# A change to a kernel

A Trainium2 kernel in raw Bass. Each change is traced through the code before it is run; then its result is given, and at the end why.

## The inputs

From the reference program:

~~~python
D_MODEL = 1024
BATCH = 1
SEQ = 256
DEPTH = 2
N_A_LAYERS = DEPTH // 2
N_B_LAYERS = DEPTH - N_A_LAYERS
D_FF = 2816
A_HEADS = 8
A_KEY_DIM = 128
A_VAL_DIM = D_MODEL // A_HEADS
A_FORGET_DIM = A_HEADS * A_KEY_DIM
A_VAL_WIDTH = A_HEADS * A_VAL_DIM
A_IN_WIDTH = 2 * A_FORGET_DIM + 2 * A_VAL_WIDTH
A_CHUNK = 64
B_WINDOWS = (128, 512, 2048)
B_DILATIONS = (1, 4, 16)
B_GROUPS = 3
B_HEADS = 16
B_HEAD_DIM = D_MODEL // B_HEADS
B_QKV_WIDTH = B_GROUPS * B_HEADS * B_HEAD_DIM
B_BLOCK = 128
NUM_BUCKETS = 32
MAX_DISTANCE = 2048
EPS = 1e-6
N_A_LAYERS_2 = DEPTH // 2
N_B_LAYERS_2 = DEPTH - N_A_LAYERS_2
HEAD_DIM = 64
SB_HEADS = D_MODEL // HEAD_DIM
SWA_Q_HEADS = D_MODEL // HEAD_DIM
SWA_KV_HEADS = 4
SWA_GROUP = SWA_Q_HEADS // SWA_KV_HEADS
WINDOW = 128
Q_BLOCK = 128
ROPE_THETA = 10000.0
RMS_EPS = 1e-6
FFN_RES_SCALE = 0.5
_drawn_inputs = setup_inputs
def setup_inputs(seed=0):
    out = dict(first_inputs(seed))
    for name, value in second_inputs(seed + 1).items():
        if name != "x":
            out[name + "_2"] = value
    return out
def setup_inputs(seed=0):
    import zlib
    import numpy as np
    out = dict(_drawn_inputs(seed))
    spreads = {}
    factors = {'k_gain': 3.381,
     'b_q_gain': 3.607,
     'ffn1_norm_2': 6.31,
     'mix_norm_2': 4.928,
     'ffn2_norm_2': 7.312,
     'kv_norm_2': 8.0,
     'swa_sinks_2': 166.074,
     'final_norm_2': 23.987}
    for name, (base, spread) in spreads.items():
        noise = np.random.default_rng([zlib.crc32(name.encode()), seed]).standard_normal(out[name].shape)
        drawn = base * np.exp(spread * noise) if base else spread * noise
        out[name] = __import__('jax').numpy.asarray(drawn.astype(out[name].dtype))
    for name, factor in factors.items():
        out[name] = (out[name] * factor).astype(out[name].dtype)
    return out
~~~

## The kernel

This version passes the check below. Parts that the changes do not touch are left out, as marked.

~~~python
from contextlib import ExitStack
import numpy as np
import concourse.bass as bass
from concourse import mybir
ALU = mybir.AluOpType
ACT = mybir.ActivationFunctionType
AX = mybir.AxisListType
F32 = mybir.dt.float32
F32R = mybir.dt.float32r
I32 = mybir.dt.int32
P = 128
T = 256
# ... lines 13 to 15 left out
FC = FF // P
# ... lines 17 to 23 left out
HEADS = 16
HD = 64
GROUPS = 3
# ... lines 27 to 31 left out
SWAPPED = 1
A_HEADS = 8
LEVELS = 8
KV_HEADS = 4
# ... lines 36 to 60 left out
        at, width = CONST_AT[name]
# ... lines 62 to 100 left out
def build_program(nc, io, upto=None):
    ctx = ExitStack()
    def sb(name, shape, dt=F32, stack=ctx):
        return stack.enter_context(nc.sbuf_tensor(name, shape, dt))
    def sem(name):
        return ctx.enter_context(nc.semaphore(name))
# ... lines 107 to 132 left out
    GAIN = {}
    rows = 0
# ... lines 135 to 173 left out
    ROW = 3 * P
    REPEAT = P // HEADS
# ... lines 176 to 215 left out
        at, width = CONST_AT[name]
# ... lines 217 to 219 left out
    region = ExitStack()
# ... lines 221 to 229 left out
    kdup = sb("kdup", [P, KV_HEADS, T], F32, region)
# ... lines 231 to 240 left out
    ps = ctx.enter_context(nc.psum_tensor("ps", [P, 8, 2 * T], F32))
# ... lines 242 to 244 left out
    BANK_LAST = 3
# ... lines 246 to 254 left out
    evac_done = sem("evac_done")
# ... lines 256 to 311 left out
    def bank_of(fill):
        return ps[:, fill % 2, :]
    def pair(ap):
        return ap.rearrange("p (c t) -> p c t", c=2)
    def r_of(e):
        return r[:, e % 2:e % 2 + 1, :].broadcast_to([P, 2, T])
# ... lines 318 to 327 left out
    before = dict(zip(order[1:], order))
    slot0 = lambda n: (n, n // 2, n % 2, kinds[n])
    FIRST_ROWS = GAIN["kv_norm"]
    LATE_LOADS = len(GAIN) - 1 + 5
    region = ExitStack()
# ... lines 333 to 364 left out
    HG_SCORES = 3
# ... lines 366 to 380 left out
    def hg_cols(hd):
        return slice(T * (hd % 2), T * (hd % 2 + 1))
# ... lines 383 to 388 left out
    region = ExitStack()
# ... lines 390 to 392 left out
    dl_v = sb("dl_v", [P, 2, GROUPS, T // P, 4 * HD], F32, region)
# ... lines 394 to 410 left out
        sem(n) for n in ("dl_scored", "dl_biased", "dl_neg", "dl_exp", "dl_rd", "dl_sc0", "dl_sc1")]
# ... lines 412 to 417 left out
    DL_OUT = 6
# ... lines 419 to 435 left out
    def dl_blocks(ap, keys):
        at0 = 0 if keys == T else GROUPS * T
        return ap[:, at0:at0 + GROUPS * keys].rearrange("p (g k) -> p g k", g=GROUPS)
    dl_ps = ps[:, DL_BANK:DL_BANK + 3, :].rearrange("p b n -> p (b n)")[:, 0:3 * GROUPS * P]
    def dl_scores(keys):
        at0 = 0 if keys == T else T
        return ps[:, DL_BANK:DL_BANK + GROUPS, at0:at0 + keys]
    def dl_rows(a, g):
# ... lines 444 to 450 stand in the diff
    sk_sp = sb("sk_sp", [P, 6 * T], F32, region)
    sk_w = sb("sk_w", [P, 4, 6 * T], F32, region)
    sk_oT = [sb(f"sk_oT{n}", [P, KC, T], F32R, region) for n in range(2)]
    sk_mask = sb("sk_mask", [P, P], F32R, region)
    sk_ident = sb("sk_ident", [P, P], F32R, region)
    region.close()
# ... lines 457 to 463 stand in the diff
    SK_TICKS = SK_SLOTS + NPAIR
    SK_BANK, SK_OUT = 2, 6
    sk_all = ps[:, SK_BANK:SK_BANK + 4, :].rearrange("p b n -> p (b n)")[:, T:7 * T]
    def sk_first(ap, odd):
        return ap[:, T + 2 * T * odd:3 * T + 2 * T * odd].rearrange("p (a t) -> p a t", a=2)
    def sk_second(ap, odd):
        return ap[:, 5 * T * odd:5 * T * odd + T].rearrange("p (a t) -> p a t", a=2)
# ... lines 471 to 477 left out
    kv_rot, kv_cos, kv_sin, kv_sum, kv_dup, kv_dupd = [
        sem(n) for n in ("kv_rot", "kv_cos", "kv_sin", "kv_sum", "kv_dup", "kv_dupd")]
    KV_ROT, KV_DUP = 6, 5
    def rope_of(which):
        return rope[:, which:which + 1, :].broadcast_to([P, 2, T])
# ... lines 483 to 489 stand in the diff
    sw_max, sw_nmax, sw_sum, sw_sink, sw_den, sw_rcp = [
        sb(n, [P, 2, 2, 4], F32, region) for n in ("sw_max", "sw_nmax", "sw_sum", "sw_sink", "sw_den", "sw_rcp")]
    sw_oT = [sb(f"sw_oT{n}", [P, KC, T], F32R, region) for n in range(2)]
# ... lines 493 to 505 stand in the diff
    sw_turn = ps[:, SW_BANK:SW_BANK + 3, :].rearrange("p b n -> p (b n)")
    def sw_keys0(ap, a):
        return ap[:, T * a:T * (a + 1)]
    def sw_keys1(ap, a):
        return ap[:, 4 * T + P * a:4 * T + P * (a + 1)]
# ... lines 511 to 514 left out
    def _(sp):
# ... lines 516 to 536 left out
        def twos(name, col, skip=0, count=None):
            st = {**stages[name], "base": stages[name]["base"] + 2 * skip}
            w, first = col
            take = columns(w)
            with sp.Fori(0, (count or st["count"]) // 2) as i:
                for j in range(2):
                    load(*at(st, i, j), "k8", take(2 * W2 * i + (first + W2 * j)))
# ... lines 544 to 551 left out
        def two_units(name, sources):
            st = stages[name]
            per = len(sources)
            with sp.Fori(0, HEADS // 8) as v:
                for j, (w, first) in enumerate(2 * sources):
                    load(*at(st, per * v + j // 2, j % 2), "k8", columns(w)(2 * W2 * v + (first + W2 * (j // per))))
        def units(name, sources):
            st = stages[name]
            per = len(sources)
            with sp.Fori(0, HEADS // 4) as u:
                for j, (w, first) in enumerate(sources):
                    load(*at(st, per // 2 * u + j // 2, j % 2), "k8", columns(w)(W2 * u + first))
# ... lines 564 to 588 left out
    def _(pe):
        pe.sem_inc(slot_done, 2)
        pe.sem_inc(first_half_done, 2)
        def products(n, n2, par, kind, hi, lo, fill, bank, wait_x=None, mid=None):
            pe.wait_ge(evac_done, fill + 1)
            k = 0
            total = sum(chunks for _, _, chunks in HALVES[kind])
            for half, (_, _, chunks) in enumerate(HALVES[kind]):
                pe.wait_ge(lo_done, 2 * n + half + 5)
                for k in range(k, k + chunks):
                    if wait_x:
                        pe.wait_ge(wait_x[0], wait_x[1] + k + 1)
                    for m in range(2):
                        out = ps[:, bank, T * m:T * (m + 1)]
                        w = slice(W2 * k + P * m, W2 * k + P * (m + 1))
                        nc.tensor.matmul(out, whi[:, par, w], hi[:, k, :], start=k == 0 and m == 0, stop=False)
                        nc.tensor.matmul(out, whi[:, par, w], lo[:, k, :], start=False, stop=False)
                        mm = nc.tensor.matmul(out, wlo[:, par, w], hi[:, k, :], start=False, stop=k == total - 1 and m == 1)
                k += 1
                if half == 0:
                    mm.then_inc(first_half_done, 1)
                    if mid:
                        mid()
            mm.then_inc(slot_done, 1)
        def value_products(n, n2, par, kind, hi, lo, fill, bank, mid=None):
            pe.wait_ge(evac_done, fill + 1)
            k = 0
            total = sum(chunks for _, _, chunks in HALVES[kind])
            for half, (_, _, chunks) in enumerate(HALVES[kind]):
                pe.wait_ge(lo_done, 2 * n + half + 5)
                for k in range(k, k + chunks):
                    for tt in range(T // P):
                        out, tok = ps[:, bank, W2 * tt:W2 * (tt + 1)], slice(P * tt, P * (tt + 1))
                        w = slice(W2 * k, W2 * (k + 1))
                        nc.tensor.matmul(out, hi[:, k, tok], whi[:, par, w], start=k == 0 and tt == 0, stop=False)
                        nc.tensor.matmul(out, hi[:, k, tok], wlo[:, par, w], start=False, stop=False)
                        mm = nc.tensor.matmul(out, lo[:, k, tok], whi[:, par, w], start=False, stop=k == total - 1 and tt == 1)
                k += 1
                if half == 0:
                    mm.then_inc(first_half_done, 1)
                    if mid:
                        mid()
            mm.then_inc(slot_done, 1)
        def wide_products(n, n2, par, kind, moving, fill, bank, waits, first=True, last=True, chunk0=0, mid=None):
            if first:
                pe.wait_ge(evac_done, fill + 1)
            k = 0
            total = sum(chunks for _, _, chunks in HALVES[kind])
            for half, (_, _, chunks) in enumerate(HALVES[kind]):
                pe.wait_ge(lo_done, 2 * n + half + 5)
                for k in range(k, k + chunks):
# ... lines 640 to 642 left out
                    for m in range(2):
# ... lines 644 to 646 left out
                        mm = nc.tensor.matmul(out[:, 0:T], wlo[:, par, w], both[:, 0:T], start=False, stop=last and k == total - 1)
                k += 1
                if half == 0:
                    mm.then_inc(first_half_done, 1)
                    if mid:
                        mid()
            mm.then_inc(slot_done, 1)
# ... lines 654 to 657 left out
        def ffn(f):
# ... lines 659 to 668 left out
            with pe.Fori(0, NPAIR // 2) as i:
                for m in range(2):
                    for j in range(2):
# ... lines 672 to 674 left out
                        wide_products(*at(st, 2 * i + m, j), "k11", hT, st["fill"] + m + 2 * i, DOWN_BANKS[m], waits,
                                      first=j == 0, last=j == 1, chunk0=FC // 2 * j)
        def out_slot(name, m, oT, o_base, mid):
# ... lines 678 to 684 left out
            if m == 0:
                pe.wait_ge(evac_done, st["fill"] + 2)
            for half in range(2):
# ... lines 688 to 690 left out
                if m < NPAIR - 1:
                    for c in range(KC):
                        mm = chunk(k, c)
                    if half == 0:
                        mm.then_inc(first_half_done, 1)
                        mid()
            if m == NPAIR - 1:
                mid()
                for c in range(KC):
# ... lines 700 to 702 left out
                    mm = chunk(2 * m + 1, c)
                    if c % 2 and c < KC - 1:
                        mm.then_inc(out_ready, 1)
            mm.then_inc(slot_done, 1)
        def hgrn():
# ... lines 708 to 711 left out
            def late(t):
# ... lines 713 to 719 left out
                for hd in hg_heads(t, 4):
# ... lines 721 to 723 left out
                    pe.wait_ge(evac_done, st["fill"] + 3 * (hd // 2) + 2 + 3)
# ... lines 725 to 732 left out
                for hd in hg_heads(t, 3):
                    par, first = hd // 2 % 2, T * (hd % 2)
# ... lines 735 to 739 left out
                    for half in range(2):
                        tok = slice(P * half, P * (half + 1))
                        for level in range(LEVELS - 1):
                            at0 = P * level + P // 2 * half
                            nc.tensor.matmul(hg_all[:, at0:at0 + P // 2], hg_E[:, hd % 2, level, tok], hg_half(hg_E[:, hd % 2, level, tok], level, 1),
                                             start=True, stop=True)
                        own = slice(first + P * half, first + P * (half + 1))
# ... lines 747 to 750 left out
            for t in range(HG_TICKS):
# ... lines 752 to 762 left out
                if t == 0:
# ... lines 764 to 770 left out
                    for g in range(GROUPS):
                        mm = nc.tensor.matmul(ps[:, HG_SCORES + g, 0:ROW], rbx8[:, P * g:P * (g + 1)], onehot[:, ROW * g:ROW * (g + 1)],
                                              start=True, stop=True)
                    mm.then_inc(bias_made, 1)
                late(t)
        def dil():
            st, e, ek = stages["dil"], reads["dil"], reads["dil"] - 1
            def steps(point):
# ... lines 779 to 788 left out
                for two in dl_due(point, DL_PV):
                    u, c = divmod(two, 2)
                    pe.wait_ge(dl_PTd, 2 * two + 2)
                    pe.wait_ge(evac_done, st["fill"] + DL_UNIT * u + DL_UNIT - 1 + 3)
                    if c == 0 and u:
                        pe.wait_ge(o_ready, 8 + 2 * u)
                    for g in range(GROUPS):
                        for tile in range(2):
                            for odd in range(2):
                                v = dl_v[:, u % 2, g, tile, HD * (2 * c + odd):HD * (2 * c + odd + 1)]
                                at0, n = (T * g, T) if tile == 0 else (GROUPS * T + P * g, P)
                                mm = nc.tensor.matmul(ps[HD * odd:HD * (odd + 1), DL_OUT, T * (c + 1) - n:T * (c + 1)], v,
                                                      dl_PT[:, odd, at0:at0 + n], start=g == 0 and tile == 0 and c == 0,
                                                      stop=g == GROUPS - 1 and tile == 1, tile_position=(0, HD * odd), skip_group_check=True)
                    mm.then_inc(dl_pv, 1)
# ... lines 804 to 816 left out
                for hd in dl_due(point, DL_SCORES):
                    u, a = divmod(hd, 4)
# ... lines 819 to 823 left out
                    first = T * (a // 2)
                    for groups in ((0, SWAPPED), (2,)):
                        for tile, keys in ((1, T), (0, P)):
                            for g in groups:
                                rows = dl_rows(a, g)
                                mm = nc.tensor.matmul(dl_scores(keys)[:, g, :], dl_q[rows, g, first + P * tile:first + P * (tile + 1)],
                                                      dl_k[rows, u % 2, g, first:first + keys], start=True, stop=True,
                                                      tile_position=(rows.start, 0))
                    mm.then_inc(dl_scored, 1)
# ... lines 833 to 850 left out
        def stick():
            st, e = stages["stick"], reads["stick"]
            def early(t):
                for u in sk_sums_at(t):
                    pe.wait_ge(sk_spd, u + 1)
                    for odd in range(2):
                        nc.tensor.matmul(sk_second(sk_all, odd), const("neg_suffix"), sk_second(sk_sp, odd),
                                         start=False, stop=True, skip_group_check=True)
                        nc.tensor.matmul(sk_first(sk_all, odd), const("neg_suffix"), sk_first(sk_sp, odd),
                                         start=False, stop=False, skip_group_check=True)
                        mm = nc.tensor.matmul(sk_first(sk_all, odd)[:, :, P:T], const("neg_ones"), sk_second(sk_sp, odd),
                                              start=False, stop=True, skip_group_check=True)
                    mm.then_inc(sk_sum, 1)
            def late(t):
                for u in sk_scores_at(t):
                    pe.wait_ge(evac_done, st["fill"] + 2 * u + 1 + 3)
                    if u:
                        pe.wait_ge(sk_wr, u)
# ... lines 869 to 880 stand in the diff
                    mm.then_inc(sk_z, 1)
                for u in sk_values_at(t):
                    pe.wait_ge(sk_wr, u + 1)
                    pe.wait_ge(evac_done, st["fill"] + SK_QK + u + 3)
                    if u:
                        pe.wait_ge(o_ready, 16 + 2 * u)
                    for c in range(2):
                        for tile, weights in enumerate((sk_first, sk_second)):
                            for odd in range(2):
                                w = weights(sk_w[:, u, :], odd)[:, c, :]
                                mm = nc.tensor.matmul(ps[HD * odd:HD * (odd + 1), SK_OUT, T * c + P * tile:T * (c + 1)],
                                                      sk_v[:, u % 2, tile, HD * (2 * c + odd):HD * (2 * c + odd + 1)], w,
                                                      start=c == 0 and tile == 0, stop=tile == 1, tile_position=(0, HD * odd),
                                                      skip_group_check=True)
                    mm.then_inc(sk_pv, 1)
# ... lines 896 to 909 left out
        def swa_kv():
# ... lines 911 to 917 left out
            pe.wait_ge(evac_done, st["fill"] + 3)
# ... lines 919 to 924 left out
        def swa():
            st, e = stages["swa"], reads["swa"]
            def early(t):
                for u in sw_at(t, 1):
                    pe.wait_ge(evac_done, st["fill"] + u + 3)
# ... lines 930 to 934 left out
                for u in sw_at(t, 3):
                    pe.wait_ge(sw_sc0, u + 1)
                    pe.wait_ge(sw_sc1, u + 1)
# ... lines 938 to 943 left out
                    tr.then_inc(sw_turned, 1)
            def late(t):
                for u in sw_at(t, 3):
                    pe.wait_ge(sw_PTd, u + 1)
# ... lines 948 to 950 left out
                    for c in range(2):
                        for tile, probs in enumerate((sw_keys0, sw_keys1)):
                            for odd in range(2):
                                mm = nc.tensor.matmul(ps[HD * odd:HD * (odd + 1), SW_OUT, T * c + P * tile:T * (c + 1)],
                                                      v2[:, tile, HD * u:HD * (u + 1)], probs(sw_PT, 2 * c + odd),
                                                      start=c == 0 and tile == 0, stop=tile == 1, tile_position=(0, HD * odd),
                                                      skip_group_check=True)
                    mm.then_inc(sw_pv, 1)
                for u in sw_at(t, 1):
                    pe.wait_ge(sw_qr, u + 1)
                    if u > 1:
# ... lines 962 to 972 stand in the diff
            for t in range(SW_TICKS):
                if t < SW_UNITS:
                    n = st["base"] + t
                    products(n, n // 2, n % 2, "k8", xg_hi, xg_lo, st["fill"] + t, t % 2,
                             wait_x=(xg_ready, g_before[e]) if t == 0 else None, mid=lambda: early(t))
# ... lines 978 to 1013 left out
        for t in range(T // P):
            for c in range(2):
                mm = nc.tensor.matmul(ps[:, BANK_LAST, t:t + 1], acc[:, T * c + P * t:T * c + P * (t + 1)], ones[:, 0:1],
                                      start=c == 0, stop=c == 1)
        mm.then_inc(ss_ready, 1)
    @block.scalar
    def _(act):
        own = CONST_AT["blk64"][0]
        act.dma_start(cst[:, 0:own], io["consts"][:, 0:own]).then_inc(const_in, 16)
        rows = lambda name, n: bass.AP(io[name].tensor, 0, [[P, n], [1, P]])
        act.dma_start(rows_in[0:FIRST_ROWS, :], rows("norm_gain", FIRST_ROWS)).then_inc(rows_arrived, 16)
# ... lines 1025 to 1034 left out
        def high_x(e, m, fill):
            act.wait_ge(evac_done, fill + 3)
# ... lines 1037 to 1055 left out
        def ffn(f):
            st = stages[f"up{f}"]
            def body(i):
                p = FPAIRS * f + i
                split_high(*ahead_of(st, i, 0), (0,))
                first = isinstance(i, int) and i == 0
                act.wait_ge(slot_done, at(st, i, 0)[0] + 3)
                act.wait_ge(gr_done, p + 1)
                nc.scalar.activation(pair(gate[:, :]), wide(UP_BANKS[0], 0), ACT.Copy).then_inc(gate_copied, 1)
                split_high(*ahead_of(st, i, 0), (1,))
                if first:
# ... lines 1067 to 1076 left out
                nc.scalar.activation(pair(h[:, :]), wide(UP_BANKS[1], 0), ACT.Copy).then_inc(h_copied, 1)
                split_high(*ahead_of(st, i, 1), (1,))
                act.wait_ge(h_made, p + 1)
                nc.scalar.activation(hidden(i, 0), pair(h[:, :]), ACT.Copy).then_inc(hhi_done, 1)
# ... lines 1081 to 1092 left out
        def hgrn():
# ... lines 1094 to 1119 left out
            def store_bias(g, quarter):
                rows = REPEAT // 2
                act.dma_start(bass.AP(bias_dram.tensor, HEADS * P * ROW * g + rows * ROW * quarter, [[4 * rows * ROW, P], [ROW, rows], [1, ROW]]),
                              bias_rows[:, g:g + 1, :].broadcast_to([P, rows, ROW])).then_inc(bias_stored, 16)
            at_mask = CONST_AT["hg_mask"][0]
            act.dma_start(hg_mask[:, :, :].rearrange("p l t -> p (l t)"), io["consts"][:, at_mask:at_mask + (LEVELS - 1) * P]).then_inc(hg_mask_in, 16)
            for t in range(HG_TICKS):
# ... lines 1127 to 1132 left out
                if t < HG_SLOTS:
# ... lines 1134 to 1142 left out
                    if j != 2:
                        act.wait_ge(evac_done, st["fill"] + t + 3)
# ... lines 1145 to 1187 left out
        def dil():
# ... lines 1189 to 1192 left out
            def steps(point):
                slot = dl_projected(point)
                if slot is not None and not dl_slot(slot)[2]:
# ... lines 1196 to 1199 left out
                    nc.scalar.activation(dl_rr[:, :], ps[:, BANK_SUM, :], ACT.Ln, scale=1.0 / HD, bias=eps[:, :]).then_inc(dl_ln, 1)
# ... lines 1201 to 1221 left out
            def squared(t):
                n = dl_qk_number(t)
                act.wait_ge(evac_done, st["fill"] + t + 3)
# ... lines 1225 to 1246 left out
        def stick():
            st = stages["stick"]
            def early(t):
                for u in sk_sums_at(t):
                    act.wait_ge(sk_sum, u + 1)
                    nc.scalar.activation(sk_w[:, u, :], sk_all, ACT.Exp).then_inc(sk_wr, 1)
            def late(t):
                for u in sk_scores_at(t):
# ... lines 1255 to 1257 left out
                    nc.scalar.activation(sk_e[:, :], sk_all, ACT.Abs).then_inc(sk_abs, 1)
# ... lines 1259 to 1278 left out
        def swa_kv():
# ... lines 1280 to 1290 left out
            nc.scalar.activation(flat(kdup[:, :, :]), ps[:, KV_DUP:KV_DUP + 2, :].rearrange("p b n -> p (b n)"), ACT.Copy).then_inc(kv_dupd, 1)
        def swa():
            st = stages["swa"]
            def early(t):
                for u in sw_at(t, 3):
                    act.wait_ge(sw_turned, u + 1)
# ... lines 1297 to 1332 left out
        for name in GAIN:
            if name != "norm_gain":
                n = int(np.prod(io[name].shape)) // P
                first = GAIN[name] - FIRST_ROWS
# ... lines 1337 to 1339 left out
        for n, name in enumerate(("k_gain", "b_q_gain")):
            src = bass.AP(io[name].tensor, 0, [[HD, GROUPS], [0, 2], [1, HD]])
            first = 2 * A_HEADS + 1 + GROUPS * n
# ... lines 1343 to 1366 left out
    def _(dve):
        dve.sem_inc(lo_done, 4)
        dve.sem_inc(evac_done, 2)
# ... lines 1370 to 1377 left out
        def update_x(e, m, source, scale):
# ... lines 1379 to 1382 left out
            op.then_inc(evac_done, 1)
# ... lines 1384 to 1392 left out
        def norm(e, between=None, cols=T, bank=BANK_SUM):
            dve.wait_ge(ss_ready, e + 1)
            nc.vector.tensor_scalar(ms[:, 0:cols], ps[:, bank, 0:cols], 1.0 / D, EPS, ALU.mult, ALU.add).then_inc(ms_ready, 1)
# ... lines 1396 to 1402 left out
            nc.vector.scalar_tensor_tensor(r[:, e % 2, 0:cols], newton[:, 1, 0:cols], 1.5, r0[:, 0:cols], ALU.add, ALU.mult).then_inc(r_ready, 1)
# ... lines 1404 to 1409 left out
        def scaled(out, fill, e, factor=None):
            if factor is None:
                op = nc.vector.tensor_tensor(pair(out), pair(bank_of(fill)), r_of(e), ALU.mult)
            else:
                op = nc.vector.scalar_tensor_tensor(pair(out), pair(bank_of(fill)), factor, r_of(e), ALU.mult, ALU.mult)
            op.then_inc(evac_done, 1)
# ... lines 1416 to 1423 left out
        def scaled_values(out, fill):
            for tt in range(T // P):
                op = nc.vector.tensor_scalar(out[:, tt, :], bank_of(fill)[:, W2 * tt:W2 * (tt + 1)], r_col[:, tt:tt + 1], None, ALU.mult)
            op.then_inc(evac_done, 1)
        def ffn(f):
            st, e = stages[f"up{f}"], reads[f"up{f}"]
            def body(i):
                p = FPAIRS * f + i
                first = isinstance(i, int) and i == 0
                split_low(*ahead_of(st, i, 0), (0,))
                dve.wait_ge(gate_copied, p + 1)
                nc.vector.tensor_tensor(pair(gate[:, :]), wide(UP_BANKS[0], 1), pair(gate[:, :]), ALU.add).then_inc(evac_done, 1)
# ... lines 1436 to 1438 left out
                dve.wait_ge(evac_done, st["fill"] + 2 * i + 3)
                nc.vector.tensor_tensor(pair(gate[:, :]), pair(gate[:, :]), r_of(e), ALU.mult).then_inc(gate_made, 1)
# ... lines 1441 to 1443 left out
                nc.vector.tensor_scalar(gate_e[:, :], gate_e[:, :], EXP_MAX, 1.0, ALU.min, ALU.add).then_inc(gate_den, 1)
                split_low(*ahead_of(st, i, 1), (0,))
                dve.wait_ge(h_copied, p + 1)
                nc.vector.tensor_tensor(pair(h[:, :]), wide(UP_BANKS[1], 1), pair(h[:, :]), ALU.add).then_inc(evac_done, 1)
                dve.wait_ge(gs_done, p + 1)
                dve.wait_ge(evac_done, st["fill"] + 2 * i + 4)
# ... lines 1450 to 1453 left out
            for m in range(NPAIR):
                split_low(*ahead_of(st, m, 0))
                dve.wait_ge(slot_done, at(st, m, 1)[0] + 3)
                nc.vector.scalar_tensor_tensor(pair(xpair(m)), wide(DOWN_BANKS[m % 2], 1), 0.5, pair(xpair(m)), ALU.mult, ALU.add).then_inc(half_added, 1)
                dve.wait_ge(half_added, NPAIR * f + m + 1)
                nc.vector.scalar_tensor_tensor(pair(xpair(m)), wide(DOWN_BANKS[m % 2], 0), 0.5, pair(xpair(m)), ALU.mult, ALU.add).then_inc(evac_done, 1)
# ... lines 1460 to 1475 left out
        def hgrn():
            st, e = stages["hgrn"], reads["hgrn"]
            def sigmoid_one(n, tile):
                dve.wait_ge(hg_e, n)
                nc.vector.tensor_scalar(tile, tile, EXP_MAX, 1.0, ALU.min, ALU.add).then_inc(hg_d, 1)
# ... lines 1481 to 1529 left out
            for t in range(HG_TICKS):
                if t < HG_SLOTS:
                    u, j = hg_slot(t)
                    n = st["base"] + t
                    if t == 1:
                        dve.wait_ge(lb_exp, 1)
                        nc.vector.tensor_tensor(lbt[:, 2, :], lbt[:, 0, :], lbt[:, 1, :], ALU.add).then_inc(lb_ready, 1)
# ... lines 1537 to 1545 left out
                    if j == 2:
                        dve.wait_ge(hg_s, 3 * u + 2)
                        for a in range(2):
                            hd, cols = 2 * u + a, slice(T * a, T * (a + 1))
                            nc.vector.tensor_scalar(hg_exp[1][:, cols], hg_exp[1][:, cols], oml[:, hd:hd + 1], lb[:, hd:hd + 1],
                                                    ALU.mult, ALU.add).then_inc(hg_f, 1)
                    if t % 3 == 0 and 0 < t <= HG_QFI:
# ... lines 1553 to 1556 left out
                        for a in range(2):
                            cols = slice(T * a, T * (a + 1))
                            nc.vector.tensor_tensor_scan(hg_c[:, cols], ones[:, 0:1].broadcast_to([P, T]),
                                                         hg_exp[1][:, cols], 0.0, ALU.mult, ALU.add).then_inc(hg_cum, 1)
                        for a in range(2):
# ... lines 1562 to 1564 left out
                            nc.vector.scalar_tensor_tensor(hg_ck[:, cols], hg_exp[2][:, cols], ln_oml[:, hd:hd + 1], hg_c[:, cols],
                                                           ALU.subtract, ALU.add).then_inc(hg_ckd, 1)
# ... lines 1567 to 1577 left out
                    else:
                        scaled(hg_raw[(0, 1, None, u % 2)[j]][:, :], st["fill"] + t, e)
# ... lines 1580 to 1605 left out
        def dil():
            st, e, ek = stages["dil"], reads["dil"], reads["dil"] - 1
            def steps(point):
# ... lines 1609 to 1624 left out
                for two in dl_due(point, DL_PV):
                    u, c = divmod(two, 2)
# ... lines 1627 to 1636 left out
                for hd in dl_due(point, DL_SCORES):
# ... lines 1638 to 1642 left out
                    for tile, keys in ((1, T), (0, P)):
                        nc.vector.tensor_tensor_reduce(dl_blocks(S, keys), dl_scores(keys), dl_bias[:, hd % 2, :, T - keys:T],
                                                       1.0, -3.0e38, ALU.add, ALU.max, dl_max[:, hd % 2, tile:tile + 1]).then_inc(dl_biased, 1)
                    dve.wait_ge(dl_biased, 2 * hd + 2)
                    nc.vector.tensor_scalar(dl_nmax[:, hd % 2, :], dl_max[:, hd % 2, :], -1.0, None, ALU.mult).then_inc(dl_neg, 1)
            nc.vector.tensor_scalar(q_gain[:, :], aux[:, HG_NORM + 1 + GROUPS:HG_NORM + 1 + 2 * GROUPS], HD ** -0.5, None, ALU.mult).then_inc(q_gain_ready, 1)
# ... lines 1649 to 1651 left out
            for t in range(DL_TICKS):
                steps(2 * t)
                if t < DL_SLOTS:
# ... lines 1655 to 1661 left out
                    else:
# ... lines 1663 to 1665 left out
                        scaled(dl_t[:, t % 2, :], st["fill"] + t, ek if j % 2 else e)
# ... lines 1667 to 1677 left out
        def stick():
            st, e = stages["stick"], reads["stick"]
            def late(t):
                for u in sk_scores_at(t):
                    dve.wait_ge(sk_ln, u + 1)
                    if u:
                        dve.wait_ge(sk_sum, u)
                    nc.vector.scalar_tensor_tensor(sk_sp[:, :], sk_all, 0.0, sk_e[:, :], ALU.max, ALU.add).then_inc(sk_spd, 1)
                for u in sk_values_at(t):
                    dve.wait_ge(sk_ohi, u + 1)
                    nc.vector.tensor_tensor(flat(sk_oT[1][:, 2 * u:2 * u + 2, :]), ps[:, SK_OUT, :],
# ... lines 1689 to 1695 stand in the diff
                    out_slot("stick_out", t - SK_SLOTS)
                    late(t)
                    continue
                dve.wait_ge(slot_done, n + 3)
                if t < SK_QK:
                    u = t // 2
# ... lines 1702 to 1712 stand in the diff
                    u = t - SK_QK
                    if u > 1:
                        dve.wait_ge(sk_pv, u - 1)
                    scaled_values(sk_v[:, u % 2, :, :], st["fill"] + t)
                split_low(n + 2, (n + 2) // 2, n % 2, kinds[n + 2], (0, 1) if t else (1,))
                late(t)
        def swa_kv():
# ... lines 1720 to 1722 left out
            for j in range(2):
                dve.wait_ge(slot_done, st["base"] + j + 3)
                if j == 0:
                    scaled(kv_t[:, :], st["fill"], e)
# ... lines 1727 to 1732 left out
            nc.vector.tensor_tensor(pair(kv_s[:, :]), pair(ps[:, KV_ROT, :]), rope_of(1), ALU.mult).then_inc(kv_sin, 1)
            dve.wait_ge(kv_cos, 1)
            dve.wait_ge(kv_sin, 1)
            nc.vector.tensor_tensor(kv_c[:, :], kv_c[:, :], kv_s[:, :], ALU.add).then_inc(kv_sum, 1)
            split_low(*ahead_of(st, 0, 1))
        def swa():
            st, e = stages["swa"], reads["swa"]
            def early(t):
                for u in sw_at(t, 1):
                    dve.wait_ge(sw_rot, u + 1)
                    if u:
                        dve.wait_ge(sw_qr, u)
                    nc.vector.tensor_tensor(pair(sw_s[:, :]), pair(ps[:, SW_OUT, :]), rope_of(1), ALU.mult).then_inc(sw_sin, 1)
                    dve.wait_ge(sw_cos, u + 1)
# ... lines 1747 to 1756 stand in the diff
                    nc.vector.tensor_tensor(flat(sw_oT[1][:, 2 * u:2 * u + 2, :]), ps[:, SW_OUT, :],
                                            flat(sw_oT[0][:, 2 * u:2 * u + 2, :]).bitcast(F32), ALU.subtract).then_inc(o_ready, 2)
                for u in sw_at(t, 1):
                    dve.wait_ge(sw_scored, u + 1)
                    if u > 1:
                        dve.wait_ge(sw_turned, u - 1)
                    for a in range(4):
                        for tile in range(2):
                            keys = T if tile else P
                            nc.vector.tensor_tensor_reduce(sw_biased(u, a, tile), sw_scores(a, tile), swa_mask[:, T - keys:T], 1.0,
                                                           sinks[:, 4 * u + a:4 * u + a + 1], ALU.add, ALU.max,
# ... lines 1768 to 1771 left out
                    nc.vector.tensor_tensor(sw_sink[:, u % 2, :, :], sw_nmax[:, u % 2, :, :],
                                            sinks[:, 4 * u:4 * u + 4].unsqueeze(1).broadcast_to([P, 2, 4]), ALU.add).then_inc(sw_dm, 1)
            def last(t):
                for u in sw_at(t, 2):
                    dve.wait_ge(sw_snk, u + 1)
                    dve.wait_ge(sw_exp, 8 * u + 8)
                    nc.vector.tensor_tensor(sw_den[:, u % 2, :, :], sw_sum[:, u % 2, :, :], sw_sink[:, u % 2, :, :], ALU.add).then_inc(sw_dn, 1)
                    dve.wait_ge(sw_dn, u + 1)
                    nc.vector.reciprocal(sw_rcp[:, u % 2, :, :], sw_den[:, u % 2, :, :]).then_inc(sw_rd, 1)
                    dve.wait_ge(sw_rd, u + 1)
# ... lines 1782 to 1788 stand in the diff
                if t < SW_UNITS:
                    dve.wait_ge(slot_done, st["base"] + t + 3)
                    if t > 1:
                        dve.wait_ge(sw_rot, t - 1)
                        dve.wait_ge(sw_cos, t - 1)
                    scaled(sw_t[:, t % 2, :], st["fill"] + t, e, HD ** -0.5)
# ... lines 1795 to 1836 left out
    def _(pool):
        pool.sem_inc(gr_done, 1)
        pool.sem_inc(hT_ready, 1)
        def add_squares(e, m):
            pool.wait_ge(acc_done, NPAIR * e + m)
            pool.wait_ge(sq_done, (NPAIR - 1) * e + m)
            nc.gpsimd.tensor_tensor(acc[:, :], acc[:, :], squares_of[m][:, :], ALU.add).then_inc(acc_done, 1)
        def ffn(f):
            st, e = stages[f"up{f}"], reads[f"up{f}"]
            pool.wait_ge(r_ready, e + 1)
            with pool.Fori(0, FPAIRS) as i:
                p = FPAIRS * f + i
                pool.wait_ge(gate_made, p + 1)
                nc.gpsimd.tensor_tensor(pair(gate_r[:, :]), pair(gate[:, :]), r_of(e), ALU.mult).then_inc(gr_done, 1)
# ... lines 1851 to 1854 left out
                nc.gpsimd.tensor_tensor(hidden(i, 1), pair(h[:, :]), hidden(i, 0).bitcast(F32), ALU.subtract).then_inc(hT_ready, 1)
# ... lines 1856 to 1860 left out
        def hgrn():
            nc.gpsimd.memset(hg_P[:, :, :], 0.0).then_inc(hg_zero, 1)
            for t in range(HG_TICKS):
# ... lines 1864 to 1880 left out
                for hd in hg_heads(t, 0):
# ... lines 1882 to 1885 left out
                    for level in range(LEVELS):
                        b = 1 << level
                        first, second = hg_half(c, level, 0), hg_half(c, level, 1)
                        middle = first[:, :, b - 1:b].broadcast_to([P, T // (2 * b), b])
# ... lines 1890 to 1898 left out
        def dil():
            st = stages["dil"]
            for point in range(2 * DL_TICKS):
                for hd in dl_due(point, DL_SCALE):
                    pool.wait_ge(dl_rd, hd + 1)
                    own = dl_S[:, hd % 2, GROUPS * T:]
# ... lines 1905 to 1911 stand in the diff
            pool.wait_ge(evac_done, st["fill"] + 3)
            pool.wait_ge(kv_rope_in, 32)
# ... lines 1914 to 1920 stand in the diff
                    if u > 1:
                        pool.wait_ge(sw_qr, u - 1)
                    nc.gpsimd.tensor_tensor(pair(sw_c[:, u % 2, :]), pair(sw_t[:, u % 2, :]), rope_of(0), ALU.mult).then_inc(sw_cos, 1)
                if u:
                    pool.wait_ge(sw_rd, u)
                    own = sw_S[:, (u - 1) % 2, 4 * T:6 * T].rearrange("p (a k) -> p a k", a=4)
                    nc.gpsimd.tensor_tensor(own, own, sw_rcp[:, (u - 1) % 2, 0, :].unsqueeze(2).broadcast_to([P, 4, P]), ALU.mult).then_inc(sw_sc0, 1)
# ... lines 1928 to 1950 left out
def swapped_heads(w):
    w = np.array(w)
    at0 = SWAPPED * HEADS * HD
    group = w[..., at0:at0 + HEADS * HD]
    w[..., at0:at0 + HEADS * HD] = group.reshape(*group.shape[:-1], HEADS // 2, 2, HD)[..., ::-1, :].reshape(group.shape)
    return w
def kernel(**inputs):
# ... lines 1958 to 1964 left out
    io = {name: nc.dram_tensor(f"in_{name}", a.shape, F32, kind="ExternalInput").ap() for name, a in arrays.items()}
    io["out"] = nc.dram_tensor("out", (1, T, D), F32, kind="ExternalOutput").ap()
# ... lines 1967 to 1969 left out
~~~

## The check

Each version is built for the chip and then run in the instruction-level simulator with its race detector on. The run must end, and the outputs must be finite and agree with the reference within bounds. A version can fail by a data race, a semaphore race, a deadlock, NaN or inf, wrong values, a read of memory that it has not written, or a refusal by the build. The simulator fills memory that was never written with NaN and refuses most reads of bytes that still belong to an earlier tile.

## Change 1, to the kernel above

~~~diff
--- before.py
+++ after.py
@@ -444,7 +444,7 @@
         odd = (a + (g == SWAPPED)) % 2
         return slice(HD * odd, HD * (odd + 1))
     region = ExitStack()
-    sk_q = sb("sk_q", [P, 2, 2, 2 * T], F32, region)
+    sk_q = sb("sk_q", [P, 2, 2 * T], F32, region)
     sk_k = sb("sk_k", [P, 2, 2 * T], F32, region)
     sk_v = sb("sk_v", [P, 2, T // P, 4 * HD], F32, region)
     sk_e = sb("sk_e", [P, 6 * T], F32, region)
@@ -457,7 +457,6 @@
     sk_const = sem("sk_const")
     sk_z, sk_abs, sk_ex, sk_ln, sk_spd, sk_sum, sk_wr = [sem(n) for n in ("sk_z", "sk_abs", "sk_ex", "sk_ln", "sk_spd", "sk_sum", "sk_wr")]
     sk_pv, sk_ohi = [sem(n) for n in ("sk_pv", "sk_ohi")]
-    sk_zero = sem("sk_zero")
     SK_UNITS = HEADS // 4
     SK_QK = 2 * SK_UNITS
     SK_SLOTS = SK_QK + SK_UNITS
@@ -483,7 +482,7 @@
     region = ExitStack()
     sw_t = sb("sw_t", [P, 2, 2 * T], F32, region)
     sw_c = sb("sw_c", [P, 2, 2 * T], F32, region)
-    sw_q = sb("sw_q", [P, 2, 2, 2 * T], F32, region)
+    sw_q = sb("sw_q", [P, 2, 2 * T], F32, region)
     sw_s = sb("sw_s", [P, 2 * T], F32, region)
     sw_S = sb("sw_S", [P, 2, 6 * T], F32, region)
     sw_PT = sb("sw_PT", [P, 6 * T], F32, region)
@@ -493,13 +492,14 @@
     region.close()
     sw_rot, sw_cos, sw_sin, sw_qr, sw_scored, sw_masked, sw_neg, sw_dm, sw_exp, sw_snk = [
         sem(n) for n in ("sw_rot", "sw_cos", "sw_sin", "sw_qr", "sw_scored", "sw_masked", "sw_neg", "sw_dm", "sw_exp", "sw_snk")]
-    sw_dn, sw_rd, sw_sc0, sw_sc1, sw_turned, sw_PTd, sw_pv, sw_ohi, sw_zero = [
-        sem(n) for n in ("sw_dn", "sw_rd", "sw_sc0", "sw_sc1", "sw_turned", "sw_PTd", "sw_pv", "sw_ohi", "sw_zero")]
+    sw_dn, sw_rd, sw_sc0, sw_sc1, sw_turned, sw_PTd, sw_pv, sw_ohi = [
+        sem(n) for n in ("sw_dn", "sw_rd", "sw_sc0", "sw_sc1", "sw_turned", "sw_PTd", "sw_pv", "sw_ohi")]
     SW_UNITS = HEADS // 4
     SW_TICKS = SW_UNITS + NPAIR
     SW_BANK, SW_OUT = 3, 7
     def sw_scores(a, tile):
-        return ps[:, SW_BANK + a // 2, T * (a % 2):T * (a % 2 + 1)] if tile else ps[:, SW_BANK + 2, P * a:P * (a + 1)]
+        c, odd = divmod(a, 2)
+        return ps[:, SW_BANK + odd, T * c:T * (c + 1)] if tile else ps[:, SW_BANK + 2, P * a:P * (a + 1)]
     def sw_biased(u, a, tile):
         S = sw_S[:, u % 2, :]
         return S[:, T * a:T * (a + 1)] if tile else S[:, 4 * T + P * a:4 * T + P * (a + 1)]
@@ -869,12 +869,12 @@
                     mask = sk_mask[:, :].unsqueeze(1).broadcast_to([P, 2, P])
                     pe.wait_ge(sk_const, 2)
                     for c in range(2):
-                        for odd in range(2):
-                            q, first = sk_q[:, u % 2, odd, T * c:T * (c + 1)], T * c
-                            nc.tensor.matmul(sk_first(sk_all, odd)[:, c, :], sk_k[:, u % 2, first:first + P], q,
-                                             start=c == 0, stop=False, skip_group_check=True)
-                            nc.tensor.matmul(sk_second(sk_all, odd)[:, c, :], sk_k[:, u % 2, first + P:first + T], q[:, P:T],
-                                             start=c == 0, stop=False, skip_group_check=True)
+                        for scores, at0 in ((sk_first, 0), (sk_second, P)):
+                            for odd in range(2):
+                                rows, first = slice(HD * odd, HD * (odd + 1)), T * c + at0
+                                nc.tensor.matmul(scores(sk_all, odd)[:, c, :], sk_k[rows, u % 2, first:first + P],
+                                                 sk_q[rows, u % 2, first:T * (c + 1)], start=c == 0, stop=False,
+                                                 tile_position=(rows.start, 0), skip_group_check=True)
                     for odd in range(2):
                         for out in (sk_first(sk_all, odd)[:, :, 0:P], sk_second(sk_all, odd)):
                             mm = nc.tensor.matmul(out, sk_ident[:, :], mask, start=False, stop=True, skip_group_check=True)
@@ -962,11 +962,12 @@
                         pe.wait_ge(sw_PTd, u - 1)
                     if u:
                         pe.wait_ge(sw_masked, 8 * u)
-                    for a in range(4):
-                        for tile, keys in ((1, T), (0, P)):
-                            first = T * (a // 2) + P * tile
-                            mm = nc.tensor.matmul(sw_scores(a, tile), sw_q[:, u % 2, a % 2, first:first + P], kdup[:, u, 0:keys],
-                                                  start=True, stop=True)
+                    for a, tile in ((0, 0), (1, 1), (2, 0), (3, 1), (0, 1), (1, 0), (2, 1), (3, 0)):
+                        c, odd = divmod(a, 2)
+                        rows, first = slice(HD * odd, HD * (odd + 1)), T * c + P * tile
+                        keys = T if tile else P
+                        mm = nc.tensor.matmul(sw_scores(a, tile), sw_q[rows, u % 2, first:first + P], kdup[rows, u, 0:keys],
+                                              start=True, stop=True, tile_position=(rows.start, 0))
                     mm.then_inc(sw_scored, 1)
             pe.wait_ge(kv_dupd, 1)
             pe.wait_ge(evac_done, stages["swa_kv"]["fill"] + 1 + 3)
@@ -1689,7 +1690,6 @@
                                             flat(sk_oT[0][:, 2 * u:2 * u + 2, :]).bitcast(F32), ALU.subtract).then_inc(o_ready, 2)
             stage_norm("stick", lambda: split_low(*ahead_of(st, 0, 0), (0,)))
             norm_columns(2, e)
-            dve.wait_ge(sk_zero, 1)
             for t in range(SK_TICKS):
                 n = st["base"] + t
                 if t >= SK_SLOTS:
@@ -1702,11 +1702,7 @@
                     if u > 1:
                         dve.wait_ge(sk_z, u - 1)
                     if t % 2 == 0:
-                        for odd in range(2):
-                            rows = slice(HD * odd, HD * (odd + 1))
-                            op = nc.vector.scalar_tensor_tensor(pair(sk_q[rows, u % 2, odd, :]), pair(bank_of(st["fill"] + t)[rows, :]), HD ** -0.5,
-                                                                r_of(e)[rows, :, :], ALU.mult, ALU.mult)
-                        op.then_inc(evac_done, 1)
+                        scaled(sk_q[:, u % 2, :], st["fill"] + t, e, HD ** -0.5)
                     else:
                         scaled(sk_k[:, u % 2, :], st["fill"] + t, e)
                 else:
@@ -1747,10 +1743,7 @@
                     dve.wait_ge(sw_sin, u + 1)
                     if u > 1:
                         dve.wait_ge(sw_scored, u - 1)
-                    for odd in range(2):
-                        rows = slice(HD * odd, HD * (odd + 1))
-                        op = nc.vector.tensor_tensor(sw_q[rows, u % 2, odd, :], sw_c[rows, u % 2, :], sw_s[rows, :], ALU.add)
-                    op.then_inc(sw_qr, 1)
+                    nc.vector.tensor_tensor(sw_q[:, u % 2, :], sw_c[:, u % 2, :], sw_s[:, :], ALU.add).then_inc(sw_qr, 1)
             def late(t):
                 for u in sw_at(t, 3):
                     dve.wait_ge(sw_ohi, u + 1)
@@ -1782,7 +1775,6 @@
                     own = sw_S[:, u % 2, 0:4 * T].rearrange("p (a k) -> p a k", a=4)
                     nc.vector.tensor_tensor(own, own, sw_rcp[:, u % 2, 1, :].unsqueeze(2).broadcast_to([P, 4, T]), ALU.mult).then_inc(sw_sc1, 1)
             stage_norm("swa", lambda: split_low(*ahead_of(st, 0, 0), (0,)))
-            dve.wait_ge(sw_zero, 1)
             for t in range(SW_TICKS):
                 early(t)
                 last(t)
@@ -1905,7 +1897,6 @@
                     nc.gpsimd.tensor_tensor(own, own, dl_rcp[:, hd % 2, 0:1].broadcast_to([P, GROUPS * P]), ALU.mult).then_inc(dl_sc0, 1)
             out_stage("dil_out")
         def stick():
-            nc.gpsimd.memset(sk_q[:, :, :, :], 0.0).then_inc(sk_zero, 1)
             out_stage("stick_out")
         def swa_kv():
             st = stages["swa_kv"]
@@ -1914,7 +1905,6 @@
             nc.gpsimd.tensor_tensor(pair(kv_c[:, :]), pair(kv_t[:, :]), rope_of(0), ALU.mult).then_inc(kv_cos, 1)
         def swa():
             st = stages["swa"]
-            nc.gpsimd.memset(sw_q[:, :, :, :], 0.0).then_inc(sw_zero, 1)
             for u in range(SW_UNITS + 1):
                 if u < SW_UNITS:
                     pool.wait_ge(evac_done, st["fill"] + u + 3)
~~~

### Trace

1. Hunks in order.
- `sk_q` goes from `[P, 2, 2, 2*T]` to `[P, 2, 2*T]`, 8192 to 4096 bytes a partition; later tensors of that region move down 4096.
- Semaphore `sk_zero` goes.
- `sw_q` shrinks the same way; `sw_s`, `sw_S`, `sw_PT` and the later ones move down.
- `sw_zero` goes; `sw_scores` with `tile` set now gives bank 3+odd, columns T*c.
- PE stick scores: K=64 row tiles at (0,0) and (64,0), new loop order.
- PE swa scores: the same, with an explicit list of eight pairs.
- DVE: `sk_zero` wait removed; `sk_q` written by one `scaled`; `sw_q` by one add; `sw_zero` wait removed.
- Pool: both memsets removed.

2. Are the stick products the same numbers? Previously `sk_q[:, u%2, odd, ...]` had the other 64 rows zero, so the K=128 sum equalled the sum over rows 64*odd to 64*odd+63. Now `sk_k[rows, ...]` and `sk_q[rows, ...]` take exactly those rows.
For c=1 and `sk_first`: first=256, keys 256:384, queries 256:512, N=256, and the output `[:, 1, :]` is 256 wide. For `sk_second`: first=384, keys 384:512, queries 384:512, N=128, and the output is 128 wide. These equal the old `q[:, P:T]` and `first + P:first + T`. Values and shapes agree.

3. Which banks do the two stick row tiles write? `sk_all` starts at column T of bank 2, and a bank is 2T. `sk_first(.,0)` covers absolute 2T..4T, bank 3; `sk_first(.,1)` covers 4T..6T, bank 4. `sk_second(.,0)` covers T..2T, bank 2; `sk_second(.,1)` covers 6T..7T, bank 5. So the row tile at 0 owns banks 2 and 3, the tile at 64 owns banks 4 and 5. The Trainium skill's PSUM page warns that different row tiles may not access one bank at the same time; here none share one.

4. Accumulation bits in stick: in each bank c=0 carries `start=True`, M=128 covers all quadrants, and c=1 in the same bank finds cleared bits and overwrites. One start per bank per unit remains. The mask matmuls then add with `start=False`, and each lies on columns already written.
Could a K=128 mask matmul overlap a row tile still writing its bank? The first mask goes to bank 3. The last score write there is followed by writes to banks 4, 2 and 5, and the mask product needs all the row groups that both tiles occupy. TensorE starts and completes matmuls in program order by the skill. This closes.

5. `sk_q` writer: `scaled(sk_q[:, u % 2, :], st["fill"] + t, e, HD ** -0.5)` does the same multiply over 128 partitions and increments `evac_done` once, as the old last `op` did. Reuse of the buffer is covered by `dve.wait_ge(sk_z, u - 1)`: at u=2 it waits for 1, that is unit 0's last matmul, after both row tiles' reads in PE order. PE waits `evac_done` at fill+2u+1+3, which covers both q (t=2u) and k (t=2u+1) with the initial 2. No unwritten byte is read: all 128 partitions by 512 columns are written.

6. The swa values: `sw_q[rows, u % 2, first:first + P]` with first = T*c + P*tile equals the old first, since c = a//2. `kdup[rows, u, 0:keys]` takes the half where the old q was nonzero. All eight (a, tile) pairs appear once: tile 0 for a=0,2,1,3; tile 1 for a=1,3,0,2. Output widths are 256 for tile 1 and 128 for tile 0, matching keys.

7. The readers of the moved scores: DVE uses `sw_scores(a, tile)` in its `tensor_tensor_reduce`, so bank placement follows the function. `sw_biased` in SBUF is unchanged. Tile-1 regions: a=0 bank 3 cols 0:256, a=2 bank 3 cols 256:512, a=1 and a=3 bank 4. Disjoint. Each matmul stands alone with `start=True`, so clearing a neighbour's bits costs nothing.

8. Do the two row tiles meet in bank 5 in swa? The sequence by row tile and bank is: 0/b5, 64/b4, 0/b5, 64/b4, 0/b3, 64/b5, 0/b3, 64/b5. Bank 5 is used by both tiles. The last write of tile 0 there is the third (N=128). The first by tile 64 is the sixth. Between them the fourth runs on the sixth's own rows with N=256 and cannot start before the third. By the skill's TensorE page matmuls keep program order in start and end, so the third ends no later than the fourth; the sixth needs the fourth's rows. The third has therefore left bank 5 by then. Neighbouring entries always have different banks: b5/b4, b4/b5, b4/b3, b3/b5. Across units, the next 0/b5 is behind `pe.wait_ge(sw_masked, 8 * u)`, which follows DVE's read of all eight outputs. This closes, on a timing argument rather than a semaphore, so some doubt stays.

9. Transposes in `sw_turn` use all of banks 3 to 5. Scores of u wait `sw_PTd` ≥ u-1, units 0 to u-2. The turn issued early in tick u+1 is unit u-2, so it has been evacuated before the scores. The reassignment within banks 3 and 4 does not alter that. The reverse, a turn over unread scores: at tick t early turns unit t-3, scores of unit t-2 came at tick t-1, and `pe.wait_ge(sw_sc1, u + 1)` alone names unit t-3. Lines around it are left out, but the set of three banks is unchanged, so the change does not touch the case.

10. `sw_q` writer: one add of `sw_c`, `sw_s` over 128 partitions, after `sw_cos` ≥ u+1 and `sw_sin` ≥ u+1, all three operands starting at partition 0; legal for VectorE. `sw_qr` is still incremented once per unit, so Pool's `sw_qr, u - 1` and DVE's `sw_qr, u` keep their counts. WAR on `sw_q` is `sw_scored, u - 1`.

11. Removed waits: did `sk_zero` order something else? It placed DVE after Pool's work of `dil_out`. DVE still runs `stage_norm("stick", ...)` first, whose `norm` waits `ss_ready`, fed by Pool's `add_squares`, so Pool's dil reads precede. `sw_zero` placed DVE after Pool's `kv_cos`; PE's `kv_dupd` wait stands before the swa slots, and DVE writes `sw_t` only after `slot_done`. The printed Pool code never waits on either semaphore.

12. Moved addresses: `sk_k` to `sk_w` and `sw_s` to `sw_PT` are first written after the new stage's first slots, behind the norm. `sk_mask` and `sk_ident` move 4096 bytes lower; their writers (behind `sk_const`) are left out, so which dil bytes they now cover cannot be formed. That is a residual risk, not a finding. Space only shrinks.

13. Operand legality: stationary and moving start at the same partition, 0 or 64, equal to `tile_position` row; outputs start at partition 0, column 0. The dil scores have the same form, and the TensorE page's position rule is met.

14. Weighing: no printed line fails. The riskiest new access is bank 5 shared by two row tiles in swa, closed by the list `(2, 0), (3, 1), (0, 1), (1, 0)`, which puts a longer matmul of the second tile between. The remaining doubts are that timing closure and the unseen `sk_mask` writer. The forecast is a pass.

Verdict before the run: it passes the check (chance of passing: 77 in 100).

### Result

The version failed with a data race.

~~~text
PsumBankConflict: PSUM bank conflict (core 0): PE WRITE(ps) and the earlier PE WRITE(ps) both use PSUM bank 5, partitions 0-31, and nothing orders them: the earlier instruction is PE instruction #11941 and engine PE is only synchronized with PE instructions through #11914. PSUM collision: two Tensor Engine matmuls from different row tiles (stationary operands at SBUF partitions 0 and 64, tiling mode 64x128) write the same PSUM bank quadrant (partitions 0-127 and 0-127) without ordering. The PE array runs different row tiles of one tiling mode concurrently; on trn2 this is NRT error 1004 (PSUM_COLLISION) at 4 or more fp32 columns per matmul and silently wrong sums at 1-2 columns.
Prior Instruction I-10095 :  PE Matmult out=[dt.float32@ps_set+2816:[[4096, 128], [1, 128]]] in=[dt.float32@kdup_set:[[1024, 64], [1, 128]], dt.float32@sw_q_set+256:[[1024, 64], [1, 128]]] start_tensor_calc=True stop_tensor_calc=True tile_size=(64, 128) tile_position=(0, 0) 
Current Instruction I-10098 :  PE Matmult out=[dt.float32@ps_set+2688:[[4096, 128], [1, 128]]] in=[dt.float32@kdup_set+65536:[[1024, 64], [1, 128]], dt.float32@sw_q_set+65536:[[1024, 64], [1, 128]]] start_tensor_calc=True stop_tensor_calc=True tile_size=(64, 128) tile_position=(64, 0) 
~~~

## Trying a fix

The message sets two row tiles of `ps` bank 5 against each other, both in unit 0. The earlier write starts at element 2816 = 5*512 + 256, which is pair (2, 0) on rows 0 to 63. The current one starts at 2688 = 5*512 + 128, pair (1, 0) on rows 64 to 127. These are the third and sixth entries of the list that the change wrote. Step 8 named them but closed the case by timing; the message counts PE as synchronized only through #11914, before #11941. Each row tile needs 2*(T + P) = 768 columns, one and a half banks, so three banks force a shared one. A repair that keeps this layout and the order of the list must order tile 0's bank 5 writes before tile 64's. A semaphore on the third matmul, awaited before the sixth, keeps the layout. Stick shares no bank between row tiles.

~~~diff
--- before.py
+++ after.py
@@ -495,4 +495,5 @@
     sw_dn, sw_rd, sw_sc0, sw_sc1, sw_turned, sw_PTd, sw_pv, sw_ohi = [
         sem(n) for n in ("sw_dn", "sw_rd", "sw_sc0", "sw_sc1", "sw_turned", "sw_PTd", "sw_pv", "sw_ohi")]
+    sw_even = sem("sw_even")
     SW_UNITS = HEADS // 4
     SW_TICKS = SW_UNITS + NPAIR
@@ -967,6 +968,10 @@
                         rows, first = slice(HD * odd, HD * (odd + 1)), T * c + P * tile
                         keys = T if tile else P
+                        if (a, tile) == (1, 0):
+                            pe.wait_ge(sw_even, u + 1)
                         mm = nc.tensor.matmul(sw_scores(a, tile), sw_q[rows, u % 2, first:first + P], kdup[rows, u, 0:keys],
                                               start=True, stop=True, tile_position=(rows.start, 0))
+                        if (a, tile) == (2, 0):
+                            mm.then_inc(sw_even, 1)
                     mm.then_inc(sw_scored, 1)
             pe.wait_ge(kv_dupd, 1)
~~~

The wait for u + 1 follows the third matmul's increment in the same queue, so it cannot deadlock, and the next increment comes after the wait. It orders both of tile 0's bank 5 writes before (1, 0) and (3, 0). Across units, `sw_masked` at 8*u follows `sw_scored`, which covers the reverse order. One semaphore comes back where two went. Left over is a fault later in swa, in lines not shown, which the stop hid. Chance of passing: 85 in 100.

The patched version passed the check.

The pass confirms the ordering of bank 5 in unit 0 and in the later units; the patched version was not run on a chip. The patch cures the fault and keeps the change whole. It gives up any overlap of `(1, 0)` and what follows with `(2, 0)`. Either order of the two tiles would serve in bank 5; the patch keeps the order of the printed list. The fault later in `swa` that the try called left over did not appear. The try's reverse order across units partly rests on a left-out line, the one that increments `sw_masked`.

## Why change 1 failed

The rule is stated by the message and by the Trainium skill's PSUM page: different row tiles may not access one bank at the same time, and software must synchronize them. Before the change each `swa` score product spanned all 128 rows, so these products formed no row tiles. The skill confirms that the hazard is real, but not that these two matmuls, with two others between, would overlap.

The trace in hindsight. Step 8 went wrong. It found the right pair, then closed it with "By the skill's TensorE page matmuls keep program order in start and end". Ordered starts and ends do not stop two row tiles from overlapping: the same page gives starts about 4 ns apart for concurrent tiles. The step added that the sixth needs the fourth's rows. The drain of one matmul overlaps the fill of the next, so this does not put the sixth after the fourth's end; it is a timing estimate and not a synchronization.

The PSUM page, cited in step 3, asks software to synchronize different row tiles on one bank. The printed loop has no wait between `(2, 0)` and `(1, 0)`, which was enough to forecast the race. Step 14 then named this very access as the riskiest and still accepted the spacing.

Step 4 leaned partly on the same program order for the stick mask products. That reason alone would be weak too, but the mask product spans all 128 rows, as the step also indicates; the patched version leaves those products unchanged and the check raised nothing there. Step 3's bank arithmetic for stick holds.

To carry over. Where matmuls run as row tiles, list the PSUM banks each tile writes; where two row tiles of one tiling mode share a bank and quadrant, require that semaphore waits, direct or through another engine, or an explicit drain order their writes, and do not accept queue order or intervening row-tile matmuls of that mode in their place.
